# A change to a kernel

A Trainium2 kernel in raw Bass. Each change is traced through the code before it is run; then its result is given, and at the end why.

## The inputs

From the reference program:

~~~python
D_MODEL = 1024
BATCH = 1
SEQ = 1024
DEPTH = 1
MEM_LEN = 256
HEAD_DIM = 64
SB_HEADS = 8
FOX_HEADS = 8
MEM_HEADS = 4
SB_WIDTH = SB_HEADS * HEAD_DIM
FOX_WIDTH = FOX_HEADS * HEAD_DIM
MEM_WIDTH = MEM_HEADS * HEAD_DIM
MIX_WIDTH = SB_WIDTH + FOX_WIDTH + MEM_WIDTH
TOTAL_HEADS = SB_HEADS + FOX_HEADS + MEM_HEADS
IN_WIDTH = 3 * SB_WIDTH + 3 * FOX_WIDTH + FOX_HEADS + MEM_WIDTH + MIX_WIDTH
Q_BLOCK = 128
EPS = 1e-6
kernel_name = "hybrid_stickbreak_fox_memxattn"
_drawn_inputs = setup_inputs
def setup_inputs(seed: int = 0) -> dict:
    key = jax.random.key(seed)
    ks = jax.random.split(key, 11)
    f32 = jnp.float32
    x = jax.random.normal(ks[0], (BATCH, SEQ, D_MODEL), f32)
    mem = jax.random.normal(ks[1], (BATCH, MEM_LEN, D_MODEL), f32)
    norm_w = 1.0 + 0.02 * jax.random.normal(ks[2], (DEPTH, D_MODEL), f32)
    w_in = jax.random.normal(ks[3], (DEPTH, D_MODEL, IN_WIDTH), f32) * D_MODEL ** -0.5
    b_forget = 0.1 * jax.random.normal(ks[4], (DEPTH, FOX_HEADS), f32)
    mem_norm_w = 1.0 + 0.02 * jax.random.normal(ks[5], (DEPTH, D_MODEL), f32)
    w_mem_kv = jax.random.normal(ks[6], (DEPTH, D_MODEL, 2 * MEM_WIDTH), f32) * D_MODEL ** -0.5
    out_norm_w = 1.0 + 0.02 * jax.random.normal(ks[7], (DEPTH, MIX_WIDTH), f32)
    w_out = jax.random.normal(ks[8], (DEPTH, MIX_WIDTH, D_MODEL), f32) * MIX_WIDTH ** -0.5
    final_norm_w = 1.0 + 0.02 * jax.random.normal(ks[9], (D_MODEL,), f32)
    return {"x": x, "mem": mem, "norm_w": norm_w, "w_in": w_in, "b_forget": b_forget,
            "mem_norm_w": mem_norm_w, "w_mem_kv": w_mem_kv, "out_norm_w": out_norm_w,
            "w_out": w_out, "final_norm_w": final_norm_w}
def setup_inputs(seed=0):
    import zlib
    import numpy as np
    out = dict(_drawn_inputs(seed))
    spreads = {}
    factors = {'norm_w': 3.402,
     'b_forget': 3.965,
     'mem_norm_w': 7.793,
     'out_norm_w': 5.732,
     'final_norm_w': 2.849}
    for name, (base, spread) in spreads.items():
        noise = np.random.default_rng([zlib.crc32(name.encode()), seed]).standard_normal(out[name].shape)
        drawn = base * np.exp(spread * noise) if base else spread * noise
        out[name] = __import__('jax').numpy.asarray(drawn.astype(out[name].dtype))
    for name, factor in factors.items():
        out[name] = (out[name] * factor).astype(out[name].dtype)
    return out
~~~

## The kernel

This version passes the check below. Parts that the changes do not touch are left out, as marked.

~~~python
from contextlib import ExitStack
import concourse.bass as bass
from concourse import mybir
ALU = mybir.AluOpType
ACT = mybir.ActivationFunctionType
AX_X = mybir.AxisListType.X
F32 = mybir.dt.float32
F32R = mybir.dt.float32r
I32 = mybir.dt.int32
P = 128
D = 1024
S = 1024
KT = D // P
NB = S // P
HD = 64
NPAIR = 4
MPAIR = 2
MEM = 256
MB = MEM // P
NT_OUT = 2 * NPAIR + MPAIR
FH = 8
CW = 512
EPS = 1e-6
SCALE = HD ** -0.5
LOWEST = -3.0e38
UNITS = 2 * NB
# ... lines 27 to 32 stand in the diff
N_TILES = MEM_TILE0 + 2 * MPAIR + 2 * MPAIR
FIRST_PIECES = 2 * FIRST_TILES
TURN_PIECES = 20
# ... lines 36 to 40 left out
SB_PIECES = [p for j, w in enumerate(["Q", "K", "V", "G0", "G1"]) for p in tile_pieces(w, j)]
FX_PIECES = [p for j, w in enumerate(["Q", "K", "V"]) for p in tile_pieces(w, j)]
LAST_PIECES = ([("memT", None, g, 1) for g in range(4)]
               + [("memK", 0, 0, 4), ("memK", 1, 1, 4), ("memV", 2, 0, 4), ("memV", 3, 1, 4)]
               + tile_pieces("memQ0", 4) + tile_pieces("memQ1", 5) + tile_pieces("memG0", 6))
PIECES = {"sb": SB_PIECES, "fx": FX_PIECES, "last": LAST_PIECES, "mm": tile_pieces("memG1", 7)}
# ... lines 47 to 53 stand in the diff
    pieces, tail = PIECES[kind], TAIL[kind]
    n_steps = STEPS[kind]
    inside = pieces[:len(pieces) - tail]
    total = sum(p[3] for p in inside)
    ends, at = [], 0
    for p in inside:
        at += p[3]
        ends.append(at)
    first, behind = ACTIVE[kind]
    issued = [min(total, max(0, (s + 1 - first) * total // (behind - first))) for s in range(n_steps)]
    parts = [issued[s] - (issued[s - 1] if s else 0) for s in range(n_steps)]
    done = [[q for q, e in enumerate(ends) if (issued[s - 1] if s else 0) < e <= issued[s]] for s in range(n_steps)]
    return parts, done, list(range(len(inside), len(pieces)))
def head_block(u):
    return u // NB, NB - 1 - u % NB
class Causal:
    @staticmethod
    def width(u):
        return (head_block(u)[1] + 1) * P
# ... lines 73 to 76 left out
    def before(u):
        return sum(Causal.count(v) for v in range(u))
class Memory:
    @staticmethod
    def width(u):
        return MEM
# ... lines 83 to 86 left out
    def before(u):
        return u
def spans(width):
    return [(c, min(c + CW, width)) for c in range(0, width, CW)]
def hybrid_layer(nc, x, mem, w_tiles, w_forget, w_out, norm_w, mem_norm_w, out_norm_w, b_forget,
# ... lines 92 to 94 left out
    with ExitStack() as ctx:
        def sb(name, shape, dt=F32):
            return ctx.enter_context(nc.sbuf_tensor(name, shape, dt))
        def sem(name):
            return ctx.enter_context(nc.semaphore(name))
# ... lines 100 to 105 left out
        work = sb("work", [P, 6, S])
        negL = sb("negL", [P, 2, S])
        y = sb("y", [P, NB, 2, HD])
        silu = sb("silu", [P, 2, S])
        diag = sb("diag", [P, 2, P])
# ... lines 111 to 116 left out
        peak = sb("peak", [P, 4 * RING])
        npeak = sb("npeak", [P, 2 * UNITS])
# ... lines 119 to 122 left out
        banks = ctx.enter_context(nc.psum_tensor("banks", [P, 8, CW], F32))
        S_BANK, T_BANK, O_BANK, PJ_BANK = 0, 3, 5, 6
# ... lines 125 to 157 left out
        f_abs, f_exp, f_ln, f_scan, negL_out, negL_in = (sem("f_abs"), sem("f_exp"), sem("f_ln"), sem("f_scan"),
                                                         sem("negL_out"), sem("negL_in"))
        w_hi, w_lo = sem("w_hi"), sem("w_lo")
        piece_ready, piece_hi, piece_done, k_dup = sem("piece_ready"), sem("piece_hi"), sem("piece_done"), sem("k_dup")
        s_ready, sb_read, fx_read = sem("s_ready"), sem("sb_read"), sem("fx_read")
        fail_masked, beta_masked, scanned, sb_p = sem("fail_masked"), sem("beta_masked"), sem("scanned"), sem("sb_p")
        diag_ready, fx_max, fx_p = sem("diag_ready"), sem("fx_max"), sem("fx_p")
        t_ready, t_hi, t_lo, pv_done = sem("t_ready"), sem("t_hi"), sem("t_lo"), sem("pv_done")
# ... lines 166 to 175 left out
        dve_step = sem("dve_step")
# ... lines 177 to 182 left out
        SB_N, LAST_N = 12, 16
        def piece_no(kind, it, q):
            if kind == "sb":
                return it * TURN_PIECES + (FIRST_PIECES + q)
            if kind in ("fx", "last"):
                return it * TURN_PIECES + (FIRST_PIECES + SB_N + q)
            return FIRST_PIECES + (NPAIR - 1) * TURN_PIECES + SB_N + LAST_N + q
# ... lines 190 to 198 left out
        def chunk_no(kind, it, g):
            return it * 48 + g if kind == "sb" else it * 48 + (24 + g) if kind != "mm" else 48 * NPAIR + g
        group_no = chunk_no
# ... lines 202 to 227 left out
        def wait_alone(eng, what, value):
            value = value if isinstance(value, int) else eng.to_reg(value)
            eng.wait_ge(consts_in, 64)
            eng.wait_ge(what, value)
# ... lines 232 to 245 left out
            def phase(kind, it):
                pieces = PIECES[kind]
                if kind == "sb":
                    for h in range(2):
                        sp.dma_start(negL[:, h, :], negL_dram[bass.ds(it * 2 + h, 1), :].broadcast_to((P, S))
                                     ).then_inc(negL_in, 16)
                tiles = 0
                for q, piece in enumerate(pieces):
                    if piece[0] == "memT" and piece[2] == 0:
                        for b in range(MB):
                            sp.dma_start(mem_rows[b], mem[0, b * P:(b + 1) * P, :]).then_inc(mem_in, 16)
                    if closes_tile(piece):
                        n = tile_no(kind, it, piece[1])
                        if kind in ("sb", "fx") or n + 3 < N_TILES:
                            load_tile(n + 3)
                        if piece[0] == "K":
                            copy_keys(target_of(kind), piece_no(kind, it, q))
                        tiles += 1
                        if tiles == 1 and kind in ("fx", "last"):
                            wait(y_out, (it * 2 + 1) * 16)
                if kind == "last":
                    for m, h in ((0, 0), (0, 1), (1, 2), (1, 3)):
                        mine, other = (slice(0, HD), slice(HD, P)) if h % 2 == 0 else (slice(HD, P), slice(0, HD))
                        wait(piece_done, piece_no(kind, it, 4 + m) + 1)
                        sp.dma_start(mem_k[other, h, :, :].bitcast(F32), mem_k[mine, h, :, :].bitcast(F32)).then_inc(k_dup, 16)
                wait(piece_done, piece_no(kind, it, len(pieces) + 1) + 1)
                sp.dma_start(yT_dram[bass.ds(out_tile(kind, it, 0), 1), :, :], silu[:, side_of(kind, 0), :]).then_inc(y_out, 16)
                if kind in ("fx", "last"):
                    wait(y_out, (it * 2 + 2) * 16)
# ... lines 275 to 334 left out
        def _(pe):
# ... lines 336 to 360 left out
            def parts_of(kind, it):
                pieces = PIECES[kind]
# ... lines 363 to 403 left out
            def scores(kind, it, u):
                h, tb = head_block(u)
                geo = geometry(kind)
                q0 = slice(tb * P, (tb + 1) * P)
                if kind == "mm":
                    q = mem_q[:, h, q0]
                    k = mem_k[:, h, :, :]
                else:
                    q = q_of(region_of(kind))[:, h, q0]
                    k = k_of(region_of(kind))[:, h, :, :]
                for i, (c0, c1) in enumerate(spans(geo.width(u))):
                    g = geo.before(u) + i
                    if g >= 3:
                        if kind == "sb":
                            pe.wait_ge(sb_read, it * 24 + (g - 2))
                        elif kind == "mm":
                            pe.wait_ge(fx_p, unit_no(kind, it, g) - 2)
                        else:
                            pe.wait_ge(fx_read, it * 24 + (g - 2))
                    o = banks[:, S_BANK + g % 3, 0:c1 - c0]
                    pe.matmul(o, q, k[:, 0, c0:c1], start=True, stop=False)
                    pe.matmul(o, q, k[:, 1, c0:c1], start=False, stop=True).then_inc(s_ready, 1)
            def transposes(kind, it, u):
                h, tb = head_block(u)
                geo = geometry(kind)
                n_sb = geo.width(u) // P
                if kind == "sb":
                    pe.wait_ge(sb_p, unit_no(kind, it, u) + 1)
                    p = work[:, RING + u % RING, :]
                else:
                    pe.wait_ge(fx_p, unit_no(kind, it, u) + 1)
                    p = work[:, u % RING, :]
                for i in range((n_sb + 3) // 4):
                    g = geo.before(u) + i
                    if g >= 2:
                        pe.wait_ge(t_lo, group_no(kind, it, g) - 1)
                    for s in range(4 * i, min(4 * i + 4, n_sb)):
                        mm = pe.transpose(banks[:, T_BANK + g % 2, (s - 4 * i) * P:(s - 4 * i + 1) * P],
                                          p[:, s * P:(s + 1) * P], ident[:, :])
                    mm.then_inc(t_ready, 1)
            def values(kind, it, u):
                h, tb = head_block(u)
                geo = geometry(kind)
# ... lines 447 to 452 stand in the diff
                for i in range((n_sb + 3) // 4):
                    g = geo.before(u) + i
                    pe.wait_ge(t_lo, group_no(kind, it, g) + 1)
                    for s in range(4 * i, min(4 * i + 4, n_sb)):
                        part = pT[:, g % 3, :, (s - 4 * i) * P:(s - 4 * i + 1) * P]
                        pe.matmul(banks[:, O_BANK, o:o + P], part[:, 0, :], v[:, s, :], start=(s == 0), stop=(s == n_sb - 1))
# ... lines 459 to 478 stand in the diff
                        next(work_left)
                    if T_LAG <= i < N_UNITS[kind] + T_LAG:
# ... lines 481 to 486 stand in the diff
                    project_out(0, range(2 * NPAIR))
                pe.wait_ge(y_ready, pair_no(kind, it) + 1)
                for c in range(2 * pairs_of(kind)):
                    q = len(pieces) + c
                    pe.wait_ge(piece_done, piece_no(kind, it, q) - 1)
                    for b in range(4):
                        mm = pe.transpose(banks[:, bank_of(kind, it, q), b * P:(b + 1) * P],
                                          y_of[c // 2][:, 4 * (c % 2) + b, :, :].rearrange("p h c -> p (h c)"), ident[:, :])
                    mm.then_inc(piece_ready, 1)
            def project_out(m, tiles):
# ... lines 497 to 501 left out
                elif m == 0:
# ... lines 503 to 514 left out
            for c in range(2):
                pe.wait_ge(x_scaled, 4 * (c + 1))
                for k in range(KT):
# ... lines 518 to 520 left out
                    for b in range(4):
                        mm = pe.transpose(banks[:, T_BANK + g % 2, b * P:(b + 1) * P], work[:, b, k * P:(k + 1) * P], ident[:, :])
# ... lines 523 to 525 left out
            for c in range(2):
                tok = slice(c * CW, (c + 1) * CW)
                for k in range(KT):
                    f = slice(k * FH, (k + 1) * FH)
                    o = banks[0:FH, S_BANK + c, :]
# ... lines 531 to 534 left out
            for q in range(FIRST_PIECES):
                if q >= 2:
                    pe.wait_ge(piece_done, q - 1)
# ... lines 538 to 548 stand in the diff
                if m >= 2:
                    project_out(m, range(2 * NPAIR))
                project_out(m, range(2 * NPAIR, NT_OUT))
        @block.scalar
        def _(act):
# ... lines 554 to 556 left out
            def evacuate(kind, it, piece, q_no, bank):
                what, tile, c, _ = piece
                act.wait_ge(piece_ready, q_no + 1)
                src = banks[:, bank, :]
                cols = slice(c * CW, (c + 1) * CW)
                if what == "Q":
                    q = q_of(target_of(kind))
                    act.activation(q[0:HD, 0, cols], src[0:HD], ACT.Copy, scale=SCALE)
                    ins = act.activation(q[HD:P, 1, cols], src[HD:P], ACT.Copy, scale=SCALE)
                elif what == "K":
                    k = k_of(target_of(kind))
                    act.activation(k[0:HD, 0, 0, cols], src[0:HD], ACT.Copy)
                    ins = act.activation(k[HD:P, 1, 0, cols], src[HD:P], ACT.Copy)
                elif what == "V":
                    ins = act.activation(v_of(target_of(kind))[:, 4 * c:4 * c + 4, :, 0:HD],
                                         src.rearrange("p (b h c) -> p b h c", b=4, h=2), ACT.Copy)
                elif what in ("G0", "G1", "memG0", "memG1"):
                    if what in ("memG0", "memG1"):
                        act.wait_ge(y_out, 16 * (2 * NPAIR - 1 + int(what[-1])))
                    ins = act.activation(silu[:, int(what[-1]), cols], src, ACT.Sigmoid)
                elif what == "memT":
                    for i in range(2):
                        k = 2 * c + i
                        ins = act.activation(memT[:, 0, k, :], src[:, i * MEM:(i + 1) * MEM], ACT.Copy, scale=mem_g[:, k:k + 1])
                elif what == "memK":
                    act.activation(mem_k[0:HD, 2 * c, 0, :], src[0:HD, 0:MEM], ACT.Copy)
                    ins = act.activation(mem_k[HD:P, 2 * c + 1, 0, :], src[HD:P, 0:MEM], ACT.Copy)
                elif what == "memV":
                    for b in range(MB):
                        ins = act.activation(mem_v[:, b, 2 * c:2 * c + 2, 0:HD],
                                             src[:, b * P:(b + 1) * P].rearrange("p (h c) -> p h c", h=2), ACT.Copy)
                elif what in ("memQ0", "memQ1"):
                    h = 2 * int(what[-1])
                    act.activation(mem_q[0:HD, h, cols], src[0:HD], ACT.Copy, scale=SCALE)
                    ins = act.activation(mem_q[HD:P, h + 1, cols], src[HD:P], ACT.Copy, scale=SCALE)
                ins.then_inc(piece_hi, 1)
            def evacuate_and_split(kind, it, q):
                pieces = PIECES[kind]
# ... lines 595 to 599 left out
            def sigmoids(it, u):
                h, tb = head_block(u)
                if u >= RING:
                    act.wait_ge(t_ready, it * 48 + Causal.before(u - RING + 1))
                for i, (c0, c1) in enumerate(spans(Causal.width(u))):
                    g = Causal.before(u) + i
                    act.wait_ge(s_ready, chunk_no("sb", it, g) + 1)
                    src = banks[:, S_BANK + g % 3, 0:c1 - c0]
                    act.activation(work[:, u % RING, c0:c1], src, ACT.Sigmoid, scale=-1.0)
                    act.activation(work[:, RING + u % RING, c0:c1], src, ACT.Sigmoid).then_inc(sb_read, 1)
            def exponentials(kind, it, u):
                act.wait_ge(fx_max, unit_no(kind, it, u) + 1)
                h, tb = head_block(u)
                p = work[:, u % RING, 0:geometry(kind).width(u)]
                if kind == "mm":
                    if u >= RING:
                        act.wait_ge(t_ready, group_no(kind, it, u - RING) + 1)
                    act.activation(p, banks[:, S_BANK + u % 3, 0:MEM], ACT.Exp, bias=npeak[:, u:u + 1],
                                   accum_out=rowsum[:, h * NB + tb:h * NB + tb + 1]).then_inc(fx_p, 1)
                else:
                    act.activation(p, p, ACT.Exp, bias=npeak[:, u:u + 1], accum_out=rowsum[:, h * NB + tb:h * NB + tb + 1]).then_inc(fx_p, 1)
            def upper_parts(kind, it, u):
                geo = geometry(kind)
                n_sb = geo.width(u) // P
                for i in range((n_sb + 3) // 4):
                    g = geo.before(u) + i
                    n = min(4, n_sb - 4 * i) * P
                    act.wait_ge(t_ready, group_no(kind, it, g) + 1)
                    if g >= 3:
                        act.wait_ge(pv_done, group_no(kind, it, g) - 2)
                    act.activation(pT[:, g % 3, 0, 0:n], banks[:, T_BANK + g % 2, 0:n],
                                   ACT.Copy).then_inc(t_hi, 1)
            def output_lo(kind, it, half):
                geo = geometry(kind)
                act.wait_ge(pv_done, group_no(kind, it, geo.before(4 * half + 4)))
# ... lines 635 to 638 left out
            def mem_norm(stage):
                if stage == 0:
                    act.wait_ge(mem_in, 16 * MB)
                    for b in range(MB):
                        act.activation(work[:, RING + 2, :], mem_rows[b], ACT.Square, accum_out=rs[:, 2, b:b + 1]).then_inc(mem_ssq, 1)
                        act.wait_ge(mem_ssq, b + 1)
                else:
                    act.wait_ge(mem_rstd, 1)
                    for b in range(MB):
                        act.activation(mem_rows[b], mem_rows[b], ACT.Copy, scale=rs[:, 1, b:b + 1]).then_inc(mem_scaled, 1)
# ... lines 649 to 651 left out
            def y_hi(m):
                act.wait_ge(yb_in[m % 2], 16 * (m // 2 + 1))
                if m >= 2:
# ... lines 655 to 671 stand in the diff
                        y_hi(Y_STEP[i])
                    for q in done[i]:
                        evacuate_and_split(kind, it, q)
                    if T_LAG <= i < N_UNITS[kind] + T_LAG:
# ... lines 676 to 681 stand in the diff
            act.activation(w_parts[:, 0, 0, :], w_raw[:, :], ACT.Copy).then_inc(w_hi, 1)
            for b in range(NB):
                if b < 4:
# ... lines 685 to 687 left out
                act.activation(work[:, 4, :], work[:, b % 4, :], ACT.Square, accum_out=ssq[:, 0, b, 0:1]).then_inc(x_ssq, 1)
                act.wait_ge(x_ssq, b + 1)
                if b % 4 == 3:
                    act.wait_ge(x_rstd, b // 4 + 1)
                    for i in range(4):
                        act.activation(work[:, i, :], work[:, i, :], ACT.Copy, scale=rs[:, 1, b - 3 + i:b - 2 + i]).then_inc(x_scaled, 1)
                    act.wait_ge(consts_in, 64)
                    for k in range(KT):
                        g = (b // 4) * KT + k
                        act.wait_ge(xT_ready, g + 1)
                        act.activation(hT[:, 0, k, (b // 4) * CW:(b // 4 + 1) * CW], banks[:, T_BANK + g % 2, :], ACT.Copy,
                                       scale=in_g[:, k:k + 1]).then_inc(xT_hi, 1)
                if b == 3:
                    split_hi(1, 1)
                    act.wait_ge(wf_in, 16)
                    act.activation(forget_hi, diag[:, 0, 0:KT * FH], ACT.Copy).then_inc(wf_hi, 1)
            act.wait_ge(f_abs, 1)
            act.activation(work[0:FH, 2, :], work[0:FH, 1, :], ACT.Exp, scale=-1.0).then_inc(f_exp, 1)
            act.wait_ge(f_exp, 1)
            act.activation(work[0:FH, 3, :], work[0:FH, 2, :], ACT.Ln, bias=1.0).then_inc(f_ln, 1)
            for q in range(FIRST_PIECES):
# ... lines 709 to 719 stand in the diff
                cols = slice(c % 2 * CW, (c % 2 + 1) * CW)
                act.activation(mem_hl[:, 0, c // 2, cols], silu[:, c // 2, cols], ACT.Copy).then_inc(my_hi, 1)
            for m in range(NB):
# ... lines 723 to 727 left out
                act.activation(squares, res[m % RING], ACT.Square, accum_out=rs[:, 2, 0:1]).then_inc(res_ssq, 1)
        @block.gpsimd
        def _(pool):
            fill_one, fill_zero, fill_lowest = pool.to_reg(1.0), pool.to_reg(0.0), pool.to_reg(LOWEST)
# ... lines 732 to 735 left out
            def masks(it, u):
                h, tb = head_block(u)
                wait_alone(pool, sb_read, it * 24 + Causal.before(u + 1))
                blk = slice(tb * P, (tb + 1) * P)
                f, b = work[:, u % RING, blk], work[:, RING + u % RING, blk]
                pool.affine_select(out=f, in_=f, compare_op=ALU.is_gt, fill=fill_one, base=0, pattern=[[-1, P]],
                                   channel_multiplier=1).then_inc(fail_masked, 1)
                pool.affine_select(out=b, in_=b, compare_op=ALU.is_gt, fill=fill_zero, base=0, pattern=[[-1, P]],
                                   channel_multiplier=1).then_inc(beta_masked, 1)
            def diagonal(kind, it, u):
                h, tb = head_block(u)
                if u >= 2:
                    wait_alone(pool, fx_read, it * 24 + Causal.before(u - 1))
                pool.affine_select(out=diag[:, u % 2, :], in_=negL[:, h, tb * P:(tb + 1) * P], compare_op=ALU.is_ge,
                                   fill=fill_lowest, base=0, pattern=[[-1, P]], channel_multiplier=1).then_inc(diag_ready, 1)
            def maybe_split(kind, it, q):
                pieces = PIECES[kind]
                if closes_tile(pieces[q]):
# ... lines 754 to 772 stand in the diff
            pool.wait_ge(ident_zero, 1)
            pool.affine_select(out=ident[:, :], in_=ident[:, :], compare_op=ALU.not_equal, fill=1.0, base=0,
                               pattern=[[-1, P]], channel_multiplier=1).then_inc(ident_done, 1)
            split_lo(0, 0)
            split_lo(1, 1)
            pool.wait_ge(wf_hi, 1)
# ... lines 779 to 789 stand in the diff
                pool.tensor_tensor(wo_hl[j][:, 1, :], wo_raw[j % 3], wo_hl[j][:, 0, :].bitcast(F32), ALU.subtract).then_inc(wo_lo, 1)
        @block.vector
        def _(dve):
            steps = {"base": 0, "n": 0}
            def link(ins):
                steps["n"] += 1
                ins.then_inc(dve_step, 1)
                dve.wait_ge(dve_step, steps["base"] + steps["n"])
            def rsqrt(v, n, mean, last=None):
                r, half, t = rs[:, 0, 0:n], rs[:, 2, 0:n], rs[:, 1, 0:n]
                link(dve.tensor_scalar(half, v, 1.0 / mean, EPS, ALU.mult, ALU.add))
                link(dve.tensor_scalar(t.bitcast(I32), half.bitcast(I32), 1, None, ALU.logical_shift_right))
                link(dve.tensor_scalar(r.bitcast(I32), t.bitcast(I32), -1.0, float(0x5F3759DF), ALU.mult, ALU.add))
                link(dve.tensor_scalar(half, half, -0.5, None, ALU.mult))
# ... lines 804 to 807 left out
            def evacuate(kind, piece, n_hi, bank):
# ... lines 809 to 814 left out
                if what == "Q":
                    q = q_of(target_of(kind))
                    scaled(q[HD:P, 0, cols], src[0:HD], q[0:HD, 0, cols])
                    ins = scaled(q[0:HD, 1, cols], src[HD:P], q[HD:P, 1, cols])
                elif what == "K":
                    k = k_of(target_of(kind))
                    dve.tensor_tensor(k[0:HD, 0, 1, cols], src[0:HD], k[0:HD, 0, 0, cols].bitcast(F32), ALU.subtract)
                    ins = dve.tensor_tensor(k[HD:P, 1, 1, cols], src[HD:P], k[HD:P, 1, 0, cols].bitcast(F32), ALU.subtract)
                elif what == "V":
                    v = v_of(target_of(kind))[:, 4 * c:4 * c + 4, :, :]
                    ins = dve.tensor_tensor(v[:, :, :, HD:P], src.rearrange("p (b h c) -> p b h c", b=4, h=2),
                                            v[:, :, :, 0:HD].bitcast(F32), ALU.subtract)
                elif what in ("G0", "G1", "memG0", "memG1"):
                    g = silu[:, int(what[-1]), cols]
                    ins = dve.tensor_tensor(g, src, g, ALU.mult)
                elif what == "memT":
                    for i in range(2):
                        k = 2 * c + i
                        ins = dve.scalar_tensor_tensor(out=memT[:, 1, k, :], in0=src[:, i * MEM:(i + 1) * MEM],
                                                       scalar=mem_g[:, k:k + 1], in1=memT[:, 0, k, :].bitcast(F32),
                                                       op0=ALU.mult, op1=ALU.subtract)
                elif what == "memK":
                    dve.tensor_tensor(mem_k[0:HD, 2 * c, 1, :], src[0:HD, 0:MEM], mem_k[0:HD, 2 * c, 0, :].bitcast(F32), ALU.subtract)
                    ins = dve.tensor_tensor(mem_k[HD:P, 2 * c + 1, 1, :], src[HD:P, 0:MEM],
                                            mem_k[HD:P, 2 * c + 1, 0, :].bitcast(F32), ALU.subtract)
                elif what == "memV":
                    for b in range(MB):
                        v = mem_v[:, b, 2 * c:2 * c + 2, :]
                        ins = dve.tensor_tensor(v[:, :, HD:P], src[:, b * P:(b + 1) * P].rearrange("p (h c) -> p h c", h=2),
                                                v[:, :, 0:HD].bitcast(F32), ALU.subtract)
                elif what in ("memQ0", "memQ1"):
                    h = 2 * int(what[-1])
# ... lines 847 to 896 stand in the diff
                        g = geo.before(u) + i
                        n = min(4, n_sb - 4 * i) * P
                        dve.wait_ge(t_hi, group_no(kind, it, g) + 1)
                        part = pT[:, g % 3, :, 0:n]
                        dve.tensor_tensor(part[:, 1, :], banks[:, T_BANK + g % 2, 0:n], part[:, 0, :].bitcast(F32),
                                          ALU.subtract).then_inc(t_lo, 1)
                def output(half):
# ... lines 904 to 906 left out
                    dve.tensor_tensor(o, banks[:, O_BANK, :].rearrange("p (b c) -> p b c", b=4)[:, :, 0:HD], o_tmp[:, :, :],
                                      ALU.add).then_inc(o_read, 1)
                    dve.wait_ge(o_read, half_no(kind, it, half) + 1)
                    if kind != "sb":
                        sums = rowsum[:, half // 2 * NB + b0:half // 2 * NB + b0 + 4]
                        link(dve.reciprocal(rinv[:, :], sums))
# ... lines 913 to 925 stand in the diff
                    for q in done[i]:
                        piece(q)
# ... lines 928 to 938 stand in the diff
                for pair in range(n_pairs):
                    yv = y_of[pair].rearrange("p b h c -> p (b h) c")
                    r = rs[:, 0, UNITS * pair:UNITS * (pair + 1)]
                    ins = dve.tensor_tensor(yv, yv, r.unsqueeze(2).broadcast_to((P, UNITS, HD)), ALU.mult)
                ins.then_inc(y_ready, 1)
                for q in last:
                    piece(q)
                for c in range(2 * n_pairs):
                    q = len(pieces) + c
                    dve.wait_ge(piece_ready, piece_no(kind, it, q) + 1)
                    g = silu[:, side_of(kind, c // 2), c % 2 * CW:(c % 2 + 1) * CW]
                    t = out_tile(kind, it, c // 2)
                    dve.scalar_tensor_tensor(out=g, in0=banks[:, bank_of(kind, it, q), :], scalar=out_g[:, bass.ds(t, 1)], in1=g,
                                             op0=ALU.mult, op1=ALU.mult).then_inc(piece_done, 1)
# ... lines 953 to 956 left out
            for c in range(2):
# ... lines 958 to 964 left out
                for k in range(KT):
# ... lines 966 to 968 left out
                    dve.scalar_tensor_tensor(out=hT[:, 1, k, cols], in0=banks[:, T_BANK + g % 2, :], scalar=in_g[:, k:k + 1],
                                             in1=hT[:, 0, k, cols].bitcast(F32), op0=ALU.mult, op1=ALU.subtract).then_inc(xT_lo, 1)
            u, a, m, one, cum = (work[0:FH, i, :] for i in (0, 1, 4, 2, 5))
            dve.wait_ge(f_logit, 2)
            for c in range(2):
                link(dve.tensor_scalar(u[:, c * CW:(c + 1) * CW], banks[0:FH, S_BANK + c, :], b_f[:, 0:1], None, ALU.add))
            dve.scalar_tensor_tensor(out=a, in0=u, scalar=-1.0, in1=u, op0=ALU.mult, op1=ALU.max).then_inc(f_abs, 1)
            link(dve.tensor_scalar(m, u, -1.0, 0.0, ALU.mult, ALU.max))
            dve.wait_ge(f_ln, 1)
            link(dve.tensor_tensor(m, m, work[0:FH, 3, :], ALU.add))
            link(dve.memset(one, 1.0))
            dve.tensor_tensor_scan(cum, one, m, 0.0, ALU.mult, ALU.add).then_inc(f_scan, 1)
# ... lines 981 to 994 stand in the diff
                cols = slice(c % 2 * CW, (c % 2 + 1) * CW)
                dve.tensor_tensor(mem_hl[:, 1, c // 2, cols], silu[:, c // 2, cols], mem_hl[:, 0, c // 2, cols].bitcast(F32),
                                  ALU.subtract).then_inc(my_lo, 1)
            dve.wait_ge(fin_in, 16)
            for m in range(NB):
                b = m % 2
                r = res[m % RING]
                dve.wait_ge(proj_out, m + 1)
                dve.wait_ge(xb_in[m % RING], 16 * (m // RING + 1))
                dve.tensor_tensor(r, banks[:, 2 * b:2 * b + 2, :].rearrange("p b c -> p (b c)"), r, ALU.add).then_inc(res_sum, 1)
# ... lines 1005 to 1008 left out
                dve.scalar_tensor_tensor(out=r, in0=r, scalar=rs[:, 0, 0:1], in1=final_g, op0=ALU.mult,
                                         op1=ALU.mult).then_inc(res_done, 1)
# ... lines 1011 to 1022 left out
    for it in range(NPAIR):
# ... lines 1024 to 1044 left out
~~~

## The check

Each version is built for the chip and then run in the instruction-level simulator with its race detector on. The run must end, and the outputs must be finite and agree with the reference within bounds. A version can fail by a data race, a semaphore race, a deadlock, NaN or inf, wrong values, a read of memory that it has not written, or a refusal by the build. The simulator fills memory that was never written with NaN and refuses most reads of bytes that still belong to an earlier tile.

## Change 1, to the kernel above

~~~diff
--- before.py
+++ after.py
@@ -27,6 +27,7 @@
 EXP_LAG = 1
 T_LAG, PV_LAG = 2, 3
 RING = 3
+HEAD = 2
 FIRST_TILES = 3
 TURN_TILES = 8
 MEM_TILE0 = FIRST_TILES + TURN_TILES * (NPAIR - 1) + 5
@@ -47,7 +48,7 @@
 TAIL = {"sb": 2, "fx": 2, "last": 2, "mm": 0}
 N_UNITS = {"sb": UNITS, "fx": UNITS, "last": UNITS, "mm": 2 * UNITS}
 STEPS = {k: n + PV_LAG for k, n in N_UNITS.items()}
-ACTIVE = {"sb": (0, STEPS["sb"]), "fx": (0, STEPS["fx"]), "last": (3, STEPS["last"]), "mm": (0, UNITS)}
+ACTIVE = {"sb": (HEAD, STEPS["sb"]), "fx": (HEAD, STEPS["fx"]), "last": (HEAD + 2, STEPS["last"]), "mm": (HEAD, UNITS)}
 WO_STEP = {2: 0, 5: 1, 8: 2, 11: 3, 17: 4, 20: 5, 23: 6, 26: 7, 29: 8, 32: 9}
 Y_STEP = {18: 0, 24: 1}
 def plan(kind):
@@ -447,6 +448,8 @@
                 n_sb = geo.width(u) // P
                 v = mem_v[:, :, h, :] if kind == "mm" else v_of(region_of(kind))[:, :, h, :]
                 half = u // 4
+                if u == 0 and kind in ("sb", "fx", "last"):
+                    pe.wait_ge(piece_done, it * TURN_PIECES + (FIRST_PIECES + (0 if kind == "sb" else 6)))
                 if u % 4 == 0 and half:
                     pe.wait_ge(o_read, half_no(kind, it, half))
                 o = (tb % 4) * P
@@ -459,20 +462,23 @@
                         mm = pe.matmul(banks[:, O_BANK, o:o + HD], part[:, 1, :], v[:, s, 0:HD], start=False,
                                        stop=(s == n_sb - 1), skip_group_check=True)
                     mm.then_inc(pv_done, 1)
-            def phase(kind, it):
-                pieces = PIECES[kind]
-                issue, done, last = plan(kind)
+            def head(kind, it):
                 if kind == "sb":
-                    pe.wait_ge(piece_done, it * TURN_PIECES + FIRST_PIECES)
+                    pe.wait_ge(piece_done, it * TURN_PIECES + 4)
                     pe.wait_ge(k_dup, it * 64 + 32)
                 elif kind == "mm":
                     pe.wait_ge(k_dup, NPAIR * 64 + 64)
-                    pe.wait_ge(piece_done, piece_no("last", NPAIR - 1, LAST_N - 1) + 1)
+                    pe.wait_ge(piece_done, piece_no("last", NPAIR - 1, 12))
                 else:
                     pe.wait_ge(k_dup, it * 64 + 64)
-                    pe.wait_ge(piece_done, it * TURN_PIECES + (FIRST_PIECES + 6))
+                    pe.wait_ge(piece_done, it * TURN_PIECES + (FIRST_PIECES + 4))
+                for i in range(HEAD):
+                    scores(kind, it, i)
+            def phase(kind, it, following=None):
+                pieces = PIECES[kind]
+                issue, done, last = plan(kind)
                 work_left = parts_of(kind, it)
-                for i in range(STEPS[kind]):
+                for i in range(HEAD, STEPS[kind]):
                     if i < N_UNITS[kind]:
                         scores(kind, it, i)
                     for _ in range(issue[i]):
@@ -481,6 +487,8 @@
                         transposes(kind, it, i - T_LAG)
                     if PV_LAG <= i:
                         values(kind, it, i - PV_LAG)
+                if following:
+                    head(*following)
                 for _ in work_left:
                     pass
                 if kind == "mm":
@@ -538,11 +546,12 @@
                 for _ in project("QKV"[q // 2], q // 2, (q // 2) % 2, q % 2, PJ_BANK + q % 2):
                     pass
             pe.wait_ge(negL_out, 16)
+            head("sb", 0)
             with pe.Fori(0, NPAIR - 1) as it:
-                phase("sb", it)
-                phase("fx", it)
-            phase("sb", NPAIR - 1)
-            phase("last", NPAIR - 1)
+                phase("sb", it, ("fx", it))
+                phase("fx", it, ("sb", it + 1))
+            phase("sb", NPAIR - 1, ("last", NPAIR - 1))
+            phase("last", NPAIR - 1, ("mm", 0))
             phase("mm", 0)
             project_out(1, range(2 * NPAIR))
             for m in range(NB):
@@ -655,17 +664,22 @@
                     act.wait_ge(proj_out, m - 1)
                 act.activation(y_hl[m % 2][:, 0, :, :], y_raw[m % 2].rearrange("p (j t) -> p j t", j=2 * NPAIR),
                                ACT.Copy).then_inc(yb_hi, 1)
-            def phase(kind, it):
+            def first_parts(kind, it, i):
+                if kind == "sb":
+                    if i < N_UNITS[kind]:
+                        sigmoids(it, i)
+                elif 0 <= i - EXP_LAG < N_UNITS[kind]:
+                    exponentials(kind, it, i - EXP_LAG)
+            def head(kind, it):
+                for i in range(HEAD):
+                    first_parts(kind, it, i)
+            def phase(kind, it, following=None):
                 pieces = PIECES[kind]
                 issue, done, last = plan(kind)
-                for i in range(STEPS[kind]):
-                    if kind == "sb":
-                        if i < N_UNITS[kind]:
-                            sigmoids(it, i)
-                    elif 0 <= i - EXP_LAG < N_UNITS[kind]:
-                        exponentials(kind, it, i - EXP_LAG)
-                    if kind == "last" and i < 2:
-                        mem_norm(i)
+                for i in range(HEAD, STEPS[kind]):
+                    first_parts(kind, it, i)
+                    if kind == "last" and i < HEAD + 2:
+                        mem_norm(i - HEAD)
                     if kind == "mm" and i in WO_STEP:
                         w_out_hi(WO_STEP[i])
                     if kind == "mm" and i in Y_STEP:
@@ -676,6 +690,8 @@
                         upper_parts(kind, it, i - T_LAG)
                     if PV_LAG <= i and (i - PV_LAG) % 4 == 3:
                         output_lo(kind, it, (i - PV_LAG) // 4)
+                if following:
+                    head(*following)
                 for q in last:
                     evacuate_and_split(kind, it, q)
             act.wait_ge(w_in_dma, 16)
@@ -709,11 +725,12 @@
                 evacuate("fx", 0, ("QKV"[q // 2], q // 2, q % 2, 8), q, PJ_BANK + q % 2)
                 if q % 2:
                     split_hi(q // 2 + 2, (q // 2) % 2)
+            head("sb", 0)
             with act.Fori(0, NPAIR - 1) as it:
-                phase("sb", it)
-                phase("fx", it)
-            phase("sb", NPAIR - 1)
-            phase("last", NPAIR - 1)
+                phase("sb", it, ("fx", it))
+                phase("fx", it, ("sb", it + 1))
+            phase("sb", NPAIR - 1, ("last", NPAIR - 1))
+            phase("last", NPAIR - 1, ("mm", 0))
             phase("mm", 0)
             for c in range(2 * MPAIR):
                 act.wait_ge(piece_done, piece_no("mm", 0, len(PIECES["mm"]) + c) + 1)
@@ -754,19 +771,24 @@
                     n = tile_no(kind, it, pieces[q][1])
                     if kind in ("sb", "fx") or n + 2 < N_TILES:
                         split_lo(n + 2, tile_parity(kind, it, pieces[q][1]))
-            def phase(kind, it):
-                pieces = PIECES[kind]
+            def head(kind, it):
+                if kind in ("fx", "last"):
+                    wait_alone(pool, negL_in, it * 32 + 32)
+                for i in range(HEAD):
+                    mask(kind, it, i)
+            def mask(kind, it, i):
+                if kind == "sb" and i < UNITS:
+                    masks(it, i)
+                elif kind in ("fx", "last") and i < UNITS:
+                    diagonal(kind, it, i)
+            def phase(kind, it, following=None):
                 issue, done, last = plan(kind)
-                if kind in ("fx", "last"):
-                    wait_alone(pool, negL_in, (it + 1) * 32)
-                for i in range(STEPS[kind]):
-                    if kind == "sb":
-                        if i < N_UNITS[kind]:
-                            masks(it, i)
-                    elif kind != "mm" and i < UNITS:
-                        diagonal(kind, it, i)
+                for i in range(HEAD, STEPS[kind]):
+                    mask(kind, it, i)
                     for q in done[i]:
                         maybe_split(kind, it, q)
+                if following:
+                    head(*following)
                 for q in last:
                     maybe_split(kind, it, q)
             pool.memset(ident[:, :], 0.0).then_inc(ident_zero, 1)
@@ -779,11 +801,12 @@
             pool.tensor_tensor(forget_lo, diag[:, 0, 0:KT * FH], forget_hi.bitcast(F32), ALU.subtract).then_inc(wf_lo, 1)
             for t in range(FIRST_TILES):
                 split_lo(t + 2, t % 2)
+            head("sb", 0)
             with pool.Fori(0, NPAIR - 1) as it:
-                phase("sb", it)
-                phase("fx", it)
-            phase("sb", NPAIR - 1)
-            phase("last", NPAIR - 1)
+                phase("sb", it, ("fx", it))
+                phase("fx", it, ("sb", it + 1))
+            phase("sb", NPAIR - 1, ("last", NPAIR - 1))
+            phase("last", NPAIR - 1, ("mm", 0))
             phase("mm", 0)
             for j in range(NT_OUT):
                 pool.wait_ge(wo_hi, j + 1)
@@ -847,50 +870,55 @@
                     scaled(mem_q[HD:P, h, cols], src[0:HD], mem_q[0:HD, h, cols])
                     ins = scaled(mem_q[0:HD, h + 1, cols], src[HD:P], mem_q[HD:P, h + 1, cols])
                 ins.then_inc(piece_done, 1)
-            def phase(kind, it):
+            def stick(kind, it, u):
+                w = Causal.width(u)
+                f, b = work[:, u % RING, :], work[:, RING + u % RING, :]
+                dve.wait_ge(fail_masked, it * UNITS + (u + 1))
+                left = f[:, w - 1:0:-1]
+                dve.tensor_tensor_scan(left, left, left, 1.0, ALU.mult, ALU.bypass).then_inc(scanned, 1)
+                dve.wait_ge(beta_masked, it * UNITS + (u + 1))
+                dve.wait_ge(scanned, it * UNITS + (u + 1))
+                dve.tensor_tensor(b[:, 0:w - 1], b[:, 0:w - 1], f[:, 1:w], ALU.mult).then_inc(sb_p, 1)
+            def logits(kind, it, u):
+                h, tb = head_block(u)
+                if u >= RING:
+                    dve.wait_ge(t_ready, group_no(kind, it, Causal.before(u - RING + 1)))
+                dve.wait_ge(diag_ready, it * UNITS + (u + 1))
+                start, n = LOWEST, 4 * (u % RING)
+                for i, (c0, c1) in enumerate(spans(Causal.width(u))):
+                    g = Causal.before(u) + i
+                    wait_alone(dve, s_ready, chunk_no(kind, it, g) + 1)
+                    cuts = [(a, b) for a, b in ((c0, min(c1, tb * P)), (max(c0, tb * P), c1)) if a < b]
+                    for a, b in cuts:
+                        bias = diag[:, u % 2, :] if a == tb * P else negL[:, h, a:b]
+                        ins = dve.tensor_tensor_reduce(out=work[:, u % RING, a:b], in0=banks[:, S_BANK + g % 3, a - c0:b - c0],
+                                                       in1=bias, scale=1.0, scalar=start, op0=ALU.add, op1=ALU.max,
+                                                       accum_out=peak[:, n:n + 1])
+                        start, n = peak[:, n:n + 1], n + 1
+                        if b == c1:
+                            ins.then_inc(fx_read, 1)
+                            wait_alone(dve, fx_read, it * 24 + (g + 1))
+                        else:
+                            steps["n"] += 1
+                            ins.then_inc(dve_step, 1)
+                            wait_alone(dve, dve_step, steps["base"] + steps["n"])
+                dve.tensor_scalar(npeak[:, u:u + 1], start, -1.0, None, ALU.mult).then_inc(fx_max, 1)
+            def mem_max(kind, it, u):
+                dve.wait_ge(s_ready, chunk_no(kind, it, u) + 1)
+                top = peak[:, 4 * (u % RING):4 * (u % RING) + 1]
+                link(dve.reduce_max(top, banks[:, S_BANK + u % 3, 0:MEM], AX_X))
+                dve.tensor_scalar(npeak[:, u:u + 1], top, -1.0, None, ALU.mult).then_inc(fx_max, 1)
+            def rows(kind, it, u):
+                (stick if kind == "sb" else mem_max if kind == "mm" else logits)(kind, it, u)
+            def head(kind, it):
+                for u in range(HEAD):
+                    rows(kind, it, u)
+            def phase(kind, it, following=None):
                 pieces = PIECES[kind]
                 issue, done, last = plan(kind)
                 geo = geometry(kind)
                 def piece(q):
                     evacuate(kind, pieces[q], hi_no(kind, it, q), bank_of(kind, it, q))
-                def stick(u):
-                    w = Causal.width(u)
-                    f, b = work[:, u % RING, :], work[:, RING + u % RING, :]
-                    dve.wait_ge(fail_masked, it * UNITS + (u + 1))
-                    left = f[:, w - 1:0:-1]
-                    dve.tensor_tensor_scan(left, left, left, 1.0, ALU.mult, ALU.bypass).then_inc(scanned, 1)
-                    dve.wait_ge(beta_masked, it * UNITS + (u + 1))
-                    dve.wait_ge(scanned, it * UNITS + (u + 1))
-                    dve.tensor_tensor(b[:, 0:w - 1], b[:, 0:w - 1], f[:, 1:w], ALU.mult).then_inc(sb_p, 1)
-                def logits(u):
-                    h, tb = head_block(u)
-                    if u >= RING:
-                        dve.wait_ge(t_ready, group_no(kind, it, Causal.before(u - RING + 1)))
-                    dve.wait_ge(diag_ready, it * UNITS + (u + 1))
-                    start, n = LOWEST, 4 * (u % RING)
-                    for i, (c0, c1) in enumerate(spans(Causal.width(u))):
-                        g = Causal.before(u) + i
-                        wait_alone(dve, s_ready, chunk_no(kind, it, g) + 1)
-                        cuts = [(a, b) for a, b in ((c0, min(c1, tb * P)), (max(c0, tb * P), c1)) if a < b]
-                        for a, b in cuts:
-                            bias = diag[:, u % 2, :] if a == tb * P else negL[:, h, a:b]
-                            ins = dve.tensor_tensor_reduce(out=work[:, u % RING, a:b], in0=banks[:, S_BANK + g % 3, a - c0:b - c0],
-                                                           in1=bias, scale=1.0, scalar=start, op0=ALU.add, op1=ALU.max,
-                                                           accum_out=peak[:, n:n + 1])
-                            start, n = peak[:, n:n + 1], n + 1
-                            if b == c1:
-                                ins.then_inc(fx_read, 1)
-                                wait_alone(dve, fx_read, it * 24 + (g + 1))
-                            else:
-                                steps["n"] += 1
-                                ins.then_inc(dve_step, 1)
-                                wait_alone(dve, dve_step, steps["base"] + steps["n"])
-                    dve.tensor_scalar(npeak[:, u:u + 1], start, -1.0, None, ALU.mult).then_inc(fx_max, 1)
-                def mem_max(u):
-                    dve.wait_ge(s_ready, chunk_no(kind, it, u) + 1)
-                    top = peak[:, 4 * (u % RING):4 * (u % RING) + 1]
-                    link(dve.reduce_max(top, banks[:, S_BANK + u % 3, 0:MEM], AX_X))
-                    dve.tensor_scalar(npeak[:, u:u + 1], top, -1.0, None, ALU.mult).then_inc(fx_max, 1)
                 def lower_parts(u):
                     n_sb = geo.width(u) // P
                     for i in range((n_sb + 3) // 4):
@@ -913,13 +941,10 @@
                         link(dve.tensor_tensor(o, o, rinv[:, :].unsqueeze(2).broadcast_to((P, 4, HD)), ALU.mult))
                     link(dve.tensor_tensor(o_tmp[:, :, :], o, o, ALU.mult))
                     dve.reduce_sum(ssq[:, pair, b0:b0 + 4, h], o_tmp[:, :, :], AX_X).then_inc(o_done, 1)
-                for i in range(STEPS[kind]):
+                for i in range(HEAD, STEPS[kind]):
                     if i < N_UNITS[kind] and kind != "sb":
-                        if kind == "mm":
-                            mem_max(i)
-                        else:
-                            logits(i)
-                    if kind == "last" and i == 1:
+                        rows(kind, it, i)
+                    if kind == "last" and i == HEAD + 1:
                         dve.wait_ge(mem_ssq, MB)
                         rsqrt(rs[:, 2, 0:MB], MB, D)
                         dve.tensor_copy(rs[:, 1, 0:MB], rs[:, 0, 0:MB]).then_inc(mem_rstd, 1)
@@ -928,11 +953,13 @@
                     if T_LAG <= i < N_UNITS[kind] + T_LAG:
                         lower_parts(i - T_LAG)
                     if i < N_UNITS[kind] and kind == "sb":
-                        stick(i)
+                        rows(kind, it, i)
                     if kind == "mm" and i in Y_STEP:
                         y_lo(Y_STEP[i])
                     if PV_LAG <= i and (i - PV_LAG) % 4 == 3:
                         output((i - PV_LAG) // 4)
+                if following:
+                    head(*following)
                 n_pairs = pairs_of(kind)
                 dve.wait_ge(o_done, half_no(kind, it, N_UNITS[kind] // 4 - 1) + 1)
                 rsqrt(ssq[:, 0:n_pairs, :, :].rearrange("p a b h -> p (a b h)"), UNITS * n_pairs, HD)
@@ -981,14 +1008,15 @@
             for q in range(FIRST_PIECES):
                 evacuate("fx", ("QKV"[q // 2], q // 2, q % 2, 8), q, PJ_BANK + q % 2)
             before_loop = steps["n"]
+            head("sb", 0)
             with dve.Fori(0, NPAIR - 1) as it:
                 steps["base"], steps["n"] = it * TURN_STEPS + before_loop, 0
-                phase("sb", it)
-                phase("fx", it)
+                phase("sb", it, ("fx", it))
+                phase("fx", it, ("sb", it + 1))
                 assert steps["n"] == TURN_STEPS, steps["n"]
             steps["base"], steps["n"] = before_loop + (NPAIR - 1) * TURN_STEPS, 0
-            phase("sb", NPAIR - 1)
-            phase("last", NPAIR - 1)
+            phase("sb", NPAIR - 1, ("last", NPAIR - 1))
+            phase("last", NPAIR - 1, ("mm", 0))
             phase("mm", 0)
             for c in range(2 * MPAIR):
                 dve.wait_ge(my_hi, c + 1)
~~~

### Trace

1. Hunks in order.
- Constants: `HEAD = 2`. `ACTIVE` now starts at HEAD, or at HEAD+2 for "last".
- PE `values`: a new wait on `piece_done` at u == 0.
- PE: `head(kind, it)` takes over the `k_dup` waits, and the `piece_done` waits with new values, and issues scores 0 and 1 (banks S_BANK 0 to 2). `phase` starts at step HEAD and calls `head(*following)` before `for _ in work_left`.
- PE driver: `head("sb", 0)` before the loop, and `following` arguments.
- ACT: `first_parts`, `head` (work slots, rowsum, sb_read, fx_p), `mem_norm(i - HEAD)`, head before the `last` evacuations; driver likewise.
- Pool: `mask`, `head` (diag, fail_masked, beta_masked), the `negL_in` wait moved into head; driver likewise.
- DVE: `stick`, `logits`, `mem_max` hoisted, `rows`, `head` before the rsqrt and the `last` pieces; driver likewise, with `steps` unchanged in form.

2. The plan. For "sb", STEPS = 16+3 = 19, `ACTIVE` is (2, 19). At s = 2, issued = 1*total//17; at s = 18, issued = total. Steps 0 and 1 give max(0, ...) = 0, so skipping them in `range(HEAD, ...)` drops no part. For "last", first = 4, and steps 2 and 3 carry `mem_norm(0)` and `mem_norm(1)`; DVE's rsqrt runs at i == 3, after ACT's step 2 supplies `mem_ssq`. For "mm", (2, 16) ends before STEPS = 35. The plan is consistent.

3. S_BANK reuse in a head. Unit 0 has width 1024 (two chunks), unit 1 has 896 (two chunks), so g = 0..3; only g = 3 waits. Can the matmuls for g = 0..2 overwrite banks still being read by the last units? Going sb to fx, PE has run `transposes` for unit 15, behind `pe.wait_ge(sb_p, unit_no(kind, it, u) + 1)`, and sb_p follows the masks, which follow sb_read. Going fx to sb, the same place waits fx_p, which follows fx_max and hence the logits reads. Those banks are free.

4. Work slots in a head. Units 0 and 1 write slots 0 and 1 (also 3 and 4 for sb); units 15 and 13 used 0 and 1. ACT calls head after `upper_parts` of unit 15, behind `act.wait_ge(t_ready, group_no(kind, it, g) + 1)`, so the transposes are complete, and with them the work behind the sb_p or fx_p that they waited for. DVE has passed `dve.wait_ge(t_hi, ...)` for unit 15, which implies the same. No overlap here.

5. diag and negL for the fx head. Pool waits `negL_in` for it*32 + 32, the old (it+1)*32 rewritten. SP issues those loads at the start of the sb phase, so the wait can be met before the sb tail. The diag slots were last read by the previous pair's logits; pool has since waited sb_read for the sb units, and those sigmoids come on ACT after exponentials that waited fx_max. Ordered.

6. Now the `piece_done` waits, with counts. FIRST_PIECES = 6. `SB_PIECES` has five tiles of two pieces, plus two y transposes: SB_N = 12. `FX_PIECES` has Q, K, V, six pieces, plus two y transposes, 8, making TURN_PIECES = 20. `piece_no("fx", it, q)` = 20*it + 6 + 12 + q.

The fx head waits `it * TURN_PIECES + (FIRST_PIECES + 4)`: for it = 0 that is 10, i.e. the six first pieces and sb pieces 0..3 (Q0, Q1, K0, K1). Those lie in the inside part (eight pieces, tail 2 = G1), issued and evacuated before the head. V0 and V1 are covered by the new wait in `values`, 0 + 6 + 6 = 12. The fx head can proceed.

7. The sb head waits `pe.wait_ge(piece_done, it * TURN_PIECES + 4)`. At it = 0 it is 4: Q0, Q1, K0, K1 out of the first six pieces, and all six are evacuated by DVE before its own `head("sb", 0)`. Satisfied; `values` at u == 0 then waits 6 for V.

8. The sb head for the next pair is `phase("fx", it, ("sb", it + 1))`. In the first trip that is head("sb", 1), with a wait for 1*20 + 4 = 24. What has been counted by then? After the first pieces 6; after sb of it = 0, 6 + 12 = 18. Fx pieces 0..3 (Q0, Q1, K0, K1) raise it to 22. V0 and V1 raise it to 23 and 24; the y transposes to 25 and 26. So 24 asks for both V pieces.

9. Where are the fx V pieces evacuated? `TAIL` has "fx": 2 and `inside = pieces[:len(pieces) - tail]`, so inside is Q and K only, and V0, V1 (q = 4, 5) are the `last` list. `done[i]` never holds them. On DVE, `ins.then_inc(piece_done, 1)` for them comes from `for q in last: piece(q)`, which stands after `head(*following)` and after the rsqrt. On ACT, `for q in last: evacuate_and_split(kind, it, q)` also stands after its head. On PE, `for _ in work_left` stands after its head. The body of `parts_of` is left out, but the finding does not rest on it: even with V projected early, DVE is what increments.

10. Could DVE get past its head while PE is held? DVE's head("sb", 1) calls `stick(kind, it, 0)`, which begins `dve.wait_ge(fail_masked, it * UNITS + (u + 1))`, i.e. 17. Pool's `masks(1, 0)` increments it after `wait_alone(pool, sb_read, 1*24 + Causal.before(1))` = 26. ACT's `sigmoids(1, 0)` increments sb_read after `act.wait_ge(s_ready, chunk_no("sb", 1, 0) + 1)` = 49. PE increments s_ready to 49 only in scores("sb", 1, 0), which follows the wait for 24. PE waits for DVE's V pieces, DVE for pool, pool for ACT, ACT for PE: a closed ring.

11. Does another increment of `piece_done` reach 24? The printed increments are the evacuation's and the y transposes' `then_inc(piece_done, 1)`, the latter after `last`, on the same DVE queue. `piece_no` numbers every piece consistently with that. The old wait, 20*it + 6, stood after the whole fx phase, where it was reachable; the constant 4 counts correctly only for it = 0, since a later turn's Q and K are complete at 20*it + 2.

12. `k_dup` at that head: 1*64 + 32, from copying the fx phase's K after its piece closes, inside the plan; SP does not sit on V before that copy. This wait is not the blocker. In the mm head, `piece_no("last", 3, 12)` needs pieces 0..11 (through memQ1), all inside since the tail is memG0; fine, though never reached.

13. DVE step counts: the sb head uses no `link`; the fx head's links move within the same turn, so `TURN_STEPS` stays the same. The build should get through.

14. Weighing: the bank, slot and diag hand-overs traced above close, so no race is met earlier on the printed lines. At the end of the first fx phase, PE waits for `piece_done` 24 while the count cannot pass 22 on any schedule. The forecast is a hang in the first loop trip, with certainty on every schedule.

Verdict before the run: it deadlocks (chance of passing: 3 in 100).

### Result

The version deadlocked.

~~~text
DeadlockException: Deadlock detected!
simulate(): machine quiescent with 10 timeline(s) still parked — deadlock:
  Core 0: PE waits for DVE, DVE waits for PL, PL waits for ACT, ACT waits for PE.
  The program has branches, so an instruction said to be still to come may never run.
  Core 0: PE is stuck at I-9026 (FusedRegOps, just before kernel.py:425): piece_done (Sem126) is 22 and must be >= 24. DVE I-6859 (TensorScalarPtr, kernel.py:837) adds 1 on each pass of its loop, and DVE is stuck in that loop at I-7641; 53 more instructions would add to it.
  Core 0: DVE is stuck at I-7641 (TensorScalarPtr, kernel.py:878): fail_masked (Sem131) is 16 and must be >= 17. PL I-6342 (TensorScalarAffineSelect, kernel.py:758) adds 1 on each pass of its loop, and PL is stuck in that loop at I-6514; 29 more instructions would add to it.
  Core 0: PL is stuck at I-6514 (TensorScalarAffineSelect, kernel.py:758): sb_read (Sem129) is 24 and must be >= 26. ACT I-5102 (Activation, kernel.py:618) adds 1 on each pass of its loop, and ACT is stuck in that loop at I-5618; 43 more instructions would add to it.
  Core 0: ACT is stuck at I-5
~~~

## Trying a fix

Steps 8 to 11 found it: PE is stuck with `piece_done` at 22 against 24 = 1*20 + 4, DVE at `fail_masked` 16 against 17, and PL at `sb_read` 24 against 26. The message is cut inside ACT's line. Q and K are complete at `it * TURN_PIECES + 2`.

~~~diff
--- before.py
+++ after.py
@@ -465,5 +465,5 @@
             def head(kind, it):
                 if kind == "sb":
-                    pe.wait_ge(piece_done, it * TURN_PIECES + 4)
+                    pe.wait_ge(piece_done, it * TURN_PIECES + 2)
                     pe.wait_ge(k_dup, it * 64 + 32)
                 elif kind == "mm":
~~~

The sb heads now ask for 22, 42 and 62, each reached by K1 inside the fx plan. At it = 0 the new value 2 is weaker, but PE already waited for 4 at q = 5 of the first pieces, so Q and K are covered. V stays guarded in `values`. The fx, last and mm counts recount correctly. The risk is a hand-over in later heads or in left-out lines that the hang hid. Chance of passing: 85 in 100.

The patched version passed the check.

The run confirms that a threshold of 22, 42 and 62 lets every later turn through; the patched version was not run on a chip. The patch cures the fault, adds no order, and keeps the early heads. The cause's "complete at `it * TURN_PIECES + 2`" holds only from it = 1: at it = 0 they are complete at 4, where the wait at q = 5 covers them, as the forecast says.

## Why change 1 failed

A wait that moves ahead of trailing pieces may count only increments that can be made before it is met: none may depend on work behind a block that cannot finish until the wait is met. This follows from the order of the calls in each engine's `phase`. Before the change, the wait for `it * TURN_PIECES + FIRST_PIECES` stood at the start of the sb phase, after PE had issued the last pieces of the fx phase, and ACT and DVE had no work of the next sb phase in front of those pieces.

A chip would be harmed too (not run): the Trainium skill's page on debugging hangs names an unsatisfiable set of semaphore waits as a cause of hangs.

The trace in hindsight. The forecast was right, by the real cause. Steps 8 to 10 decided it, and they hold. The message prints the counts and the ring; the place of V follows from the code.

The result settles that the build accepts the program and that the first sb and fx heads were passed. The patched version settles, in the simulator only, the early reuse of banks, work slots, `diag` and `negL`, and the `k_dup` wait.

Step 12's remark on the K copy rested on the left-out `copy_keys`; step 9 named the left-out body of `parts_of` and did not need it.

To carry over. When a phase's first work is moved ahead of the previous phase's trailing pieces, recount each cumulative semaphore threshold for a later loop turn as well as the first, and check that no awaited increment depends on work that sits, on the waiting engine's own queue or on another's, behind a block that cannot finish until the wait is met.
